# A change to a kernel

A Trainium2 kernel in raw Bass. Each change is traced through the code before it is run; then its result is given, and at the end why.

## The inputs

From the reference program:

~~~python
D_MODEL = 1024
BATCH = 1
SEQ = 1024
DEPTH = 2
CTX_LEN = 256
GRID_W = 64
HGRN_HEADS = 8
HGRN_HEAD_DIM = D_MODEL // HGRN_HEADS
CHUNK = 64
CONV_WIDTH = 3
FFN_HIDDEN = ((8 * D_MODEL + 3 * 256 - 1) // (3 * 256)) * 256
N_HGRN_LAYERS = (DEPTH + 1) // 2
N_CONV_LAYERS = DEPTH // 2
N_MOD = 6
EPS = 1e-6
F_FLOOR = 1e-6
kernel_name = "hybrid_hgrn2_shortconv_dit_trunk"
_drawn_inputs = setup_inputs
def setup_inputs(seed: int = 0) -> dict:
    key = jax.random.key(seed)
    ks = jax.random.split(key, 16)
    d = D_MODEL
    def nrm(k, shape, scale):
        return scale * jax.random.normal(k, shape, jnp.float32)
    return {
        "x": nrm(ks[0], (BATCH, SEQ, d), 1.0),
        "c": nrm(ks[1], (BATCH, d), 1.0),
        "ctx": nrm(ks[2], (BATCH, CTX_LEN, d), 1.0),
        "c_ctx": nrm(ks[3], (d,), 1.0),
        "ada_w": nrm(ks[4], (DEPTH, d, N_MOD * d), 0.5 * d ** -0.5),
        "ada_b": nrm(ks[5], (DEPTH, N_MOD * d), 0.01),
        "norm_w": 1.0 + nrm(ks[6], (DEPTH, 4, d), 0.05),
        "hgrn_w_in": nrm(ks[7], (N_HGRN_LAYERS, d, 5 * d), d ** -0.5),
        "hgrn_w_out": nrm(ks[8], (N_HGRN_LAYERS, d, d), d ** -0.5),
        "hgrn_gnorm": 1.0 + nrm(ks[9], (N_HGRN_LAYERS, HGRN_HEAD_DIM), 0.05),
        "hgrn_lb": 1.0 + nrm(ks[10], (N_HGRN_LAYERS, HGRN_HEADS * HGRN_HEAD_DIM), 0.5),
        "conv_w_in": nrm(ks[11], (N_CONV_LAYERS, d, 3 * d), d ** -0.5),
        "conv_w": nrm(ks[12], (N_CONV_LAYERS, CONV_WIDTH, d), CONV_WIDTH ** -0.5),
        "conv_w_out": nrm(ks[13], (N_CONV_LAYERS, d, d), d ** -0.5),
        "ffn_w_in": nrm(ks[14], (DEPTH, d, 2 * FFN_HIDDEN), d ** -0.5),
        "ffn_w_out": nrm(ks[15], (DEPTH, FFN_HIDDEN, d), FFN_HIDDEN ** -0.5),
    }
def setup_inputs(seed=0):
    import zlib
    import numpy as np
    out = dict(_drawn_inputs(seed))
    spreads = {}
    factors = {'ctx': 37.297, 'c_ctx': 26.881, 'hgrn_gnorm': 8.731}
    for name, (base, spread) in spreads.items():
        noise = np.random.default_rng([zlib.crc32(name.encode()), seed]).standard_normal(out[name].shape)
        drawn = base * np.exp(spread * noise) if base else spread * noise
        out[name] = __import__('jax').numpy.asarray(drawn.astype(out[name].dtype))
    for name, factor in factors.items():
        out[name] = (out[name] * factor).astype(out[name].dtype)
    return out
~~~

## The kernel

This version passes the check below. Parts that the changes do not touch are left out, as marked.

~~~python
from contextlib import ExitStack
import concourse.bass as bass
from concourse import mybir
F32 = mybir.dt.float32
F32R = mybir.dt.float32r
U8 = mybir.dt.uint8
ACT = mybir.ActivationFunctionType
ALU = mybir.AluOpType
P = 128
D = 1024
KB = D // P
SEQ, CTX = 1024, 256
HALF = 512
QUARTER = 256
GRID_W = 64
HEADS = D // P
FFN = 2816
FFN_GROUPS = FFN // (2 * P)
LAT = SEQ // P
# ... lines 20 to 22 left out
LEVELS = 7
EPS = 1e-6
F_FLOOR = 1e-6
FWD, BWD = 0, 1
HEAD_PARTS = (2, 3, 0, 1, 4)
HEAD_PANELS = len(HEAD_PARTS)
# ... lines 29 to 35 left out
N_HEADS = 0
N_HGRN_OUT = N_HEADS + HEADS * HEAD_PANELS
# ... lines 38 to 45 left out
RAW_SLOTS = ((1, 2), (0, 1))
# ... lines 47 to 63 left out
O_HEADS = 0
O_CONV = O_HEADS + 2 * HEADS * HEAD_PANELS
O_END = O_CONV + 6 * KB
SCAN_BANKS = (4, 5)
U_V, U_DIAG, U_LEVEL, U_KF, U_KVF, U_KB, U_KVB, U_O, U_BC = 0, 3, 5, 19, 22, 25, 28, 31, 33
SCAN_USES = 35
# ... lines 70 to 73 left out
SCAN_STEPS = 1 + 5 * LEVELS
# ... lines 75 to 147 left out
def early(half, m):
    return (KB - 1) * half + m if m < KB - 1 else 2 * (KB - 1) + half
# ... lines 150 to 155 left out
def build_trunk(nc, x, ctx, cond, ada, ada_bias, norm_w, lb_raw, gnorm, conv_w,
# ... lines 157 to 159 left out
    def at(name, kib, shape, dt=F32):
        return nc.alloc_sbuf_tensor_at(name, shape, dt, offset=base + int(kib * 1024))
# ... lines 162 to 165 left out
    mix = at("mix", 64, [P, KB, SEQ])
# ... lines 167 to 169 left out
    mix_halves = halves_at("mixed0", (0, 2), (1, 3)), halves_at("mixed1", (0, 2), (1, 4))
    conv_h = halves_at("conv_h", (3, 7), (6, 8))
    def place(name, kib):
# ... lines 173 to 180 stand in the diff
    ada_raws = at("ada_raw", 160, [P, 2, D]), at("conv_ada_raw", 168, [P, 2, D])
    ada_first = at("ada_first", 0, [P, ADA_START, D])
# ... lines 183 to 189 left out
    mod_start = at("mod_start", 184, [P, 4, HALF])
# ... lines 191 to 199 stand in the diff
    xt_slots = tuple(tuple(at(f"xt{f}_{i}", kib, [P, D]) for i, kib in enumerate(kibs))
                     for f, kibs in enumerate(((204, 208, 160, 164), (152, 156, 160, 164))))
# ... lines 202 to 239 left out
    ident = at("ident", 214, [P, P])
# ... lines 241 to 261 left out
    gn = small("gn", 1)
# ... lines 263 to 271 left out
    out_row = small("out_row", D)
# ... lines 273 to 276 left out
    with ctx_mgr:
        psum = ctx_mgr.enter_context(nc.psum_tensor("psum", [P, 8 * HALF], F32))
        names = """panel_loaded0 panel_loaded1 w_hi_done panel_split panel_started
# ... lines 280 to 285 left out
            turned modulated modulated_v h_hi_done h_ready
# ... lines 287 to 293 stand in the diff
            product_full c_copied c_added gate_ready
            x_summed x_hi x_ready x6_summed x6_hi x6_ready""".split()
        S = {n: ctx_mgr.enter_context(nc.semaphore(n)) for n in names}
        scan_sem = [S["scan_f"], S["scan_b"]]
# ... lines 298 to 301 left out
        def bank(i, a=0, b=HALF):
            return psum[:, i * HALF + a:i * HALF + b]
        ada_row_out = [bank(0), bank(1)]
# ... lines 305 to 310 stand in the diff
            if q == CTX_Q:
# ... lines 312 to 349 left out
        def cols_of(half):
            return slice(half * HALF, (half + 1) * HALF)
# ... lines 352 to 368 left out
        def _(sp):
            def small_load(dst, src):
                sp.dma_start(dst, src).then_inc(S["small_loaded"], 16)
            def panel(n, slot, src, late=0):
                if not (isinstance(n, int) and n < 2):
                    sp.wait_ge(S["panel_split"], n - 1)
                sp.dma_start(w_raws[late][:, slot, :], src).then_inc(S[f"panel_loaded{slot}"], 16)
# ... lines 376 to 421 left out
            def stream_load(f, tb):
                src = x[tb] if f == 0 else kept[tb]
                if tb >= 4:
                    sp.wait_ge(S[f"kept{tb % 4}"], 64 * f + 16)
                    sp.wait_ge(S["turned"], T0[2 * f + 1] + 4 * ((tb - 4) // 2 + 1))
                elif f == 1:
                    sp.wait_ge(S[f"kept{tb % 4}"], 64)
                sp.dma_start(xt_slots[f][tb % 4][:, :], src).then_inc(S[f"x_loaded{tb % 4}"], 16)
            def stream_store(sub, tb, src):
                sp.wait_ge(S["x_updated"], LAT * sub + tb + 1)
                sp.dma_start(kept[tb], src).then_inc(S[f"kept{tb % 4}"], 16)
            def streams(f):
                for tb in range(LAT):
                    stream_store(2 * f, tb, xt_slots[f][tb % 4][:, :])
# ... lines 436 to 448 stand in the diff
# ... lines 449 to 452 left out
                def pair_summed(u):
                    sp.wait_ge(S["unit_summed"], summed_after(f, u, M6))
                def units_ready(k):
                    sp.wait_ge(S["unit_ready"], k + FFN_UNITS * f)
# ... lines 457 to 537 left out
        def _(pool):
# ... lines 539 to 558 left out
                                   ).then_inc(S["masks_f32"], 1)
# ... lines 560 to 566 stand in the diff
                pool.tensor_tensor(lo[:, :], raw, hi[:, :], ALU.subtract).then_inc(S["panel_split"], 1)
            def split(n, slot, places, late=0):
                pool.wait_ge(S["panel_started"], n + 1)
                split_to(n, slot, places[slot], late)
            def splits(n0, n1, places, late=0):
                with pool.Fori(n0 // 2, n1 // 2) as i:
                    for slot in range(2):
                        split(i * 2 + slot, slot, places, late)
# ... lines 575 to 597 stand in the diff
                    pool.wait_ge(S[f"raw_loaded{slot}"], count + 16 * (FFN_RAWS // 3) * f)
                def total(unit, up, gate, kind):
                    one, other, op = unit_terms(up, gate, kind)
                    pool.tensor_tensor(unit[2][:, :], one, other, op).then_inc(S["unit_summed"], 1)
                def low(k, unit, src):
                    pool.wait_ge(S["unit_hi"], k + (k0 + 1))
                    pool.tensor_tensor(unit[1][:, :], src, unit[0][:, :], ALU.subtract).then_inc(S["unit_ready"], 1)
# ... lines 605 to 707 left out
        def _(pe):
# ... lines 709 to 714 left out
            def panel_begin(n):
                pe.wait_ge(S["panel_split"], n + 1)
# ... lines 717 to 733 left out
            def turn(inst, t):
# ... lines 735 to 745 left out
                for kk in range(2):
                    for i, block in enumerate(blocks_of(q)):
                        a = kk * QUARTER + i * P
                        mm = pe.matmul(bank(b, a, a + P), chunk(stream(inst, block), 2 * f + kk),
                                       diag_of(inst, block), start=True, stop=True)
                mm.then_inc(S["turned"], 1)
            def conv_first_panels():
                places = conv_first + conv_ring[:1]
                turns_at = {(0, 1): 8, (0, 3): 9, (0, 5): 10, (0, 7): 11, (1, 4): 12, (1, 6): 13, (2, 0): 14, (2, 2): 15}
                for pos, (j, half) in enumerate(((0, 0), (1, 0), (2, 0), (2, 1), (0, 1), (1, 1))):
# ... lines 756 to 760 left out
                    pe.wait_ge(S["gemm_evac"], O_CONV + pos + 1)
                    for kb in range(KB):
# ... lines 763 to 766 left out
                        begin, mm = products(dst, places[j], kb, *conv_half(half, kb), kb == 0, kb == KB - 1)
                        if kb == 0 and half == 0:
                            begin.then_inc(S["panel_started"], 1)
                        if kb == KB - 1:
# ... lines 771 to 781 stand in the diff
                pe.wait_ge(S["ada_step"], g * 8 + 8)
                if not (isinstance(g, int) and g == 0):
                    pe.wait_ge(S["ada_evac"], g)
                for j in range(ADA_GROUP):
                    mm = pe.matmul(ada_out[:, j:j + 1], ada_acc[:, j * P:(j + 1) * P], ones[:, :],
                                   start=True, stop=True)
                mm.then_inc(S["ada_summed"], 1)
            pe.sem_inc(S["scan_full"], SCAN_USES)
            pe.sem_inc(S["panel_started"], 1)
            pe.sem_inc(S["ada_summed"], 1)
            pe.wait_ge(S["consts"], 5)
            def start_products(i):
                g = 2 * i + 1
                pe.wait_ge(S[f"ada_first{g}"], 16)
                for kb in range(KB):
                    mm = pe.matmul(ada_row_out[i], cond_pad[:, kb, :],
# ... lines 798 to 800 left out
            def start_turn(i):
                g = 2 * i + 1
                pe.wait_ge(S["ada_row_evac"], i + 1)
                for j in range(ADA_GROUP):
                    c = 2 * (ADA_GROUP * g + j)
                    mm = pe.matmul(ada_first_out[:, c:c + 2], ada_turn[:, i, j * P:(j + 1) * P], ident[:, 0:2],
# ... lines 807 to 839 left out
            def v_transposes(hh, part):
                if part == 0:
                    pe.wait_ge(S["gemm_evac"], hh * 10 + (4 + O_HEADS + 8))
                    pe.wait_ge(S["ctx_evac"], hh * 3 + (1 + 3))
                transposes(hh, U_V + part, v_t, range(4 * part, min(4 * part + 4, CHUNKS)))
            def diagonal(hh, part):
                pe.wait_ge(S["diag_ready"], hh + 1)
                b = scan_use(hh, U_DIAG + part)
                for c in range(4 * part, 4 * part + 4):
                    mm = pe.matmul(bank(b, (c % 4) * P, (c % 4 + 1) * P), chunk(k_sum, c), chunk(q, c),
                                   start=True, stop=True)
                mm.then_inc(S["scan_full"], 1)
            def level(hh, i, part):
                b = scan_use(hh, U_LEVEL + 2 * i + part)
                pe.wait_ge(S["k_merged"], hh * 4 * LEVELS + 2 * (2 * i + part) + 2)
                for d in (FWD, BWD):
                    pe.wait_ge(scan_sem[d], hh * SCAN_STEPS + (1 if i == 0 else 5 * (i - 1) + 3 + 2 * part))
                for c in range(4 * part, 4 * part + 4):
                    mm = pe.matmul(bank(b, (c % 4) * P, (c % 4 + 1) * P), chunk(k_both, c),
                                   both(q_all, c * P, 1 << i), start=True, stop=True)
                mm.then_inc(S["scan_full"], 1)
            def key_transposes(hh, d, part):
                if part == 0:
                    pe.wait_ge(scan_sem[d], hh * SCAN_STEPS + SCAN_STEPS)
                transposes(hh, (U_KF, U_KB)[d] + part, k[d], state_chunks(d)[4 * part:4 * part + 4])
            def key_values(hh, d, part):
                pe.wait_ge(S["scan_evac"], hh * ACT_EVACS + (ACT_EVACS + 3 + 3 * d + part + 1))
                b = scan_use(hh, (U_KVF, U_KVB)[d] + part)
                for j, c in enumerate(state_chunks(d)[4 * part:4 * part + 4]):
                    mm = pe.matmul(bank(b, j * P, (j + 1) * P), k_tok[:, 4 * part + j, :], v_tok[:, c, :],
                                   start=True, stop=True)
                mm.then_inc(S["scan_full"], 1)
            def outputs(hh, part):
                pe.wait_ge(S["scores_evac"], hh * SCORE_EVACS + 2 * SCORE_EVACS)
                pe.wait_ge(S["last_scores"], hh * 4 + (credit["last_scores"] + 4))
                for d in (FWD, BWD):
                    pe.wait_ge(state_sem[d], hh * STATE_OPS + 2 * STATE_OPS)
                b = scan_use(hh, U_O + part)
                for c in range(4 * part, 4 * part + 4):
                    dst = bank(b, (c % 4) * P, (c % 4 + 1) * P)
                    pe.matmul(dst, v_tok[:, CCH + c, :], scores[:, c, :], start=True, stop=False)
                    pe.matmul(dst, state[FWD][:, c, :], chunk(qd[FWD], c), start=False, stop=False)
                    mm = pe.matmul(dst, state[BWD][:, c, :], chunk(qd[BWD], c), start=False, stop=True)
                mm.then_inc(S["scan_full"], 1)
            def output_sums(hh, part):
                pe.wait_ge(S["o_squared"], hh * 2 + (credit["o_squared"] + part + 1))
                b = scan_use(hh, U_BC + part)
                pe.matmul(bank(b), ones[:, 0:1].broadcast_to([P, P]), o_sq[:, cols_of(part)], start=True, stop=True
                          ).then_inc(S["scan_full"], 1)
            def rows_products(f, dst, place, c, kb, tb, first, last):
                hi, lo = place
                tokens, cols = slice(tb % 4 * P, (tb % 4 + 1) * P), cols_of(c)
                of_hi, of_lo = (part[tb // 4][:, kb, tokens] for part in mix_halves[f])
                begin = pe.matmul(dst, of_hi, hi[:, cols], start=first, stop=False)
                pe.matmul(dst, of_hi, lo[:, cols], start=False, stop=False)
                return begin, pe.matmul(dst, of_lo, hi[:, cols], start=False, stop=last)
            def projection_rows(f, kb, n0, places):
                panel_begin(n0 + kb)
                for tb in range(2):
                    for c in range(2):
                        begin, mm = rows_products(f, bank(2 * tb + c), places[kb], c, kb, tb, kb == 0, kb == KB - 1)
                        if tb == c == 0:
                            begin.then_inc(S["panel_started"], 1)
                        if kb == KB - 1 and c == 1:
                            mm.then_inc(S["proj_full"], 1)
                        yield
            def projection_blocks(sub, inst, places):
                f = sub // 2
# ... lines 908 to 913 stand in the diff
                                                  kb == 0, kb == KB - 1)
# ... lines 915 to 927 stand in the diff
                    pe.wait_ge(S["ctx_evac"], hg * 3 + (ci + 1))
                    for kb in range(KB):
                        _, mm = products(ctx_out, ring[(parity + i) % 2], kb, hc_hi[:, kb, :], hc_lo[:, kb, :],
                                         kb == 0, kb == KB - 1)
                    mm.then_inc(S["ctx_full"], 1)
                def first_pair():
                    for slot in range(2):
                        panel_begin(N_HEADS + slot)
                    for half in range(2):
                        for kb in range(KB):
                            pe.wait_ge(S["h_ready"], 12 * half + 2 * (kb // 2) + 2)
                            for slot in range(2):
                                begin, mm = products(bank(2 * half + slot), ring[slot], kb, h_hi[:, kb, cols_of(half)],
# ... lines 941 to 949 left out
                        if half == 0:
# ... lines 951 to 955 left out
                            turn(0, 16)
                            context_block(1, 1)
# ... lines 958 to 966 stand in the diff
                                first_pair()
                            continue
# ... lines 969 to 972 left out
                    ada_sums(hg)
                it = steps()
# ... lines 975 to 980 stand in the diff
                        v_transposes(hs, part)
                        slots(1)
# ... lines 983 to 1011 left out
            with pe.Fori(0, HEADS // 2 - 1) as i:
                head(i * 2 + 1, 1, i * 2)
# ... lines 1014 to 1025 stand in the diff
                def readers_done(u, l):
# ... lines 1027 to 1177 left out
        def _(act):
            def copy(dst, src, sem, func=ACT.Copy, **kw):
                nc.scalar.activation(dst, src, func, **kw).then_inc(S[sem], 1)
            def constants():
                act.wait_ge(S["consts"], 5)
            def x_norm(inst, block, junk):
                n = D0[inst] + normed(inst).index(block)
                copy(junk[:, :], stream(inst, block), "x_squared", ACT.Square, accum_out=x_squares[:, block:block + 1])
                act.wait_ge(S["x_squared"], n + 1)
                copy(x_std[:, block:block + 1], x_squares[:, block:block + 1], "x_std_done", ACT.Sqrt,
                     scale=1.0 / D, bias=eps[:, 0:1])
            def y_norm(sub, tb, src, junk):
                n = LAT * sub + tb
                copy(junk[:, :], src, "y_squared", ACT.Square, accum_out=y_squares[:, tb:tb + 1])
                act.wait_ge(S["y_squared"], n + 1)
                copy(y_std[:, tb:tb + 1], y_squares[:, tb:tb + 1], "y_std_done", ACT.Sqrt,
                     scale=1.0 / D, bias=eps[:, 0:1])
# ... lines 1195 to 1287 left out
            def first_pair(evacuate_ctx):
                def gates_out(half):
                    for d in (FWD, BWD):
                        act.wait_ge(S["gemm_full"], 2 * half + d + 1)
# ... lines 1292 to 1298 left out
                evacuate_ctx(1, z[BWD][:, 0:CTX])
# ... lines 1300 to 1305 stand in the diff
                    o = hg * 10 + (O_HEADS + 2 * i + half)
                    act.wait_ge(S["gemm_full"], o + 1)
                    copy(dst, bank(2 * ((parity + i) % 2) + half), "gemm_evac", **kw)
                def evacuate_ctx(ci, dst):
                    act.wait_ge(S["ctx_full"], hg * 3 + (ci + 1))
# ... lines 1311 to 1322 left out
                if hs is not None:
                    act.wait_ge(S["gemm_evac"], hs * 10 + (4 + O_HEADS + 4))
                    act.wait_ge(S["ctx_evac"], hs * 3 + 3)
                    act.wait_ge(S["scan_full"], hs * SCAN_USES + SCAN_USES)
# ... lines 1327 to 1330 left out
                    for part in range(3):
                        n = min(4, CHUNKS - 4 * part)
# ... lines 1333 to 1345 stand in the diff
                        act.wait_ge(S["scan_full"], hs * SCAN_USES + (SCAN_USES + U_DIAG + 2))
                    else:
                        act.wait_ge(S["scan_full"], hs * SCAN_USES + (SCAN_USES + U_LEVEL + 2 * i - 2 + part + 1))
                    for d in (FWD, BWD):
                        if i > 0:
                            act.wait_ge(scan_sem[d], hs * SCAN_STEPS + (5 * (i - 1) + 2 + 2 * part))
# ... lines 1352 to 1360 left out
                if hg is not None and hs is not None:
# ... lines 1362 to 1375 stand in the diff
                    merge_keys(3, 1)
                if hg is not None and hs is not None:
                    evacuate_ctx(1, z[BWD][:, 0:CTX])
                merge_level(4)
                if hg is not None:
                    if hs is not None:
                        act.wait_ge(S["scan_full"], hs * SCAN_USES + (SCAN_USES + U_DIAG + 2))
                        act.wait_ge(S["scan_b"], hs * SCAN_STEPS + 1)
                    act.wait_ge(S["head_scaled"], hg + 1)
# ... lines 1385 to 1392 left out
                if hs is not None:
                    b = 1 << LAST
                    for part in range(2):
                        src = bank(scan_bank(U_LEVEL + 2 * LAST + part)).rearrange("p (c t) -> p c t", t=P)
# ... lines 1397 to 1406 stand in the diff
                    for half in range(2):
                        evacuate(3, half, cols(v_t, half, CTX))
                    evacuate_ctx(2, v_t[:, 0:CTX])
                if hs is not None:
                    for part in range(2):
                        b = scan_bank(U_O + part)
                        copy(cols(o_sq, part), bank(b), "o_squared", ACT.Square)
                    for part in range(2):
# ... lines 1415 to 1421 stand in the diff
                        evacuate(4, half, cols(g, half))
            head(0, None, 0)
            with act.Fori(0, HEADS // 2 - 1) as i:
                head(i * 2 + 1, i * 2, 1)
                head(i * 2 + 2, i * 2 + 1, 0)
            head(HEADS - 1, HEADS - 2, 1)
# ... lines 1428 to 1441 stand in the diff
                        for t in range(2 * tb - 6, 2 * tb - 2):
                            turned_raw(inst, t)
# ... lines 1444 to 1455 stand in the diff
                def c_of(u):
                    return c_sets[1 if isinstance(u, int) and u == 1 else 0]
# ... lines 1458 to 1476 left out
# ... lines 1477 to 1483 stand in the diff
                for j in range(2):
# ... lines 1485 to 1613 left out
        def _(dve):
            V = nc.vector
            def tt(dst, a, b, op, sem):
                V.tensor_tensor(dst, a, b, op).then_inc(S[sem], 1)
# ... lines 1618 to 1638 left out
            def x_norm(inst, block):
                n = D0[inst] + normed(inst).index(block)
                c = slice(block, block + 1)
                dve.wait_ge(S["x_std_done"], n + 1)
                V.reciprocal(x_rstd[:, c], x_std[:, c]).then_inc(S["x_rstd_done"], 1)
                dve.wait_ge(S["x_rstd_done"], n + 1)
                i = normed(inst).index(block)
                ring_of = 6 if inst == 0 else 4
                if i >= ring_of:
                    dve.wait_ge(S["turned"], turned_after(inst, normed(inst)[i - ring_of]))
                elif inst > 0:
                    dve.wait_ge(S["turned"], T0[inst])
                V.tensor_scalar(diag_of(inst, block), ident[:, :], x_rstd[:, c], None, ALU.mult
                                ).then_inc(S["diag_done"], 1)
# ... lines 1653 to 1672 left out
            def projection(sub, inst):
                f = sub // 2
                p = LAT * f
                dve.wait_ge(S["row_ready"], sub + 1)
                for tb in range(LAT):
# ... lines 1678 to 1680 left out
                        x_lows(f, 2 * tb - 6, 4)
# ... lines 1682 to 1692 stand in the diff
                dve.wait_ge(S[f"ada_first{2 * i}"], 16)
                for kb in range(KB):
                    src = ada_first[:, ADA_GROUP * 2 * i + kb // 2, (kb % 2) * HALF:(kb % 2 + 1) * HALF]
                    for cond_of in range(2):
                        acc = start_acc[:, i, cond_of, :]
                        weight = silu_cond[:, 2 * kb + cond_of:2 * kb + cond_of + 1]
                        if kb == 0:
                            V.tensor_scalar(acc, src, weight, None, ALU.mult).then_inc(S["start_step"], 1)
# ... lines 1701 to 1753 left out
                        V.tensor_scalar(ada_acc[:, :], src, weight, None, ALU.mult).then_inc(S["ada_step"], 1)
# ... lines 1755 to 1762 left out
            def head(gemm_of, scan_of):
# ... lines 1764 to 1800 left out
                def states(d, part):
                    order = state_chunks(d)
                    for j in range(4 * part, min(4 * part + 4, CHUNKS - 1)):
# ... lines 1804 to 1808 left out
                        def place(s):
                            return state[d][:, first + step * (1 if s == 1 else s - 2), :]
# ... lines 1811 to 1818 left out
                if hs is not None:
# ... lines 1820 to 1827 left out
                    dve.wait_ge(S["sigmoids"], hs * 4 + 4)
                    if hg is not None:
                        scale_of_head()
                    dve.wait_ge(S["gates_done"], hs * 4 + 5)
# ... lines 1832 to 1840 stand in the diff
                        tt(scores[:, 4 * part:4 * part + 4, :], bank(use).rearrange("p (c t) -> p c t", t=P),
                           ident[:, :].unsqueeze(1).broadcast_to([P, 4, P]), ALU.mult, "scores_evac")
# ... lines 1843 to 1850 left out
                    if hg is not None:
                        for a in range(2, ADA_GROUP):
                            ada_rows(hg, a)
# ... lines 1854 to 1864 stand in the diff
                        dve.wait_ge(S["orstd_ready"], hs * 2 + part + 1)
# ... lines 1866 to 1873 left out
            with dve.Fori(0, HEADS // 2 - 1) as i:
# ... lines 1875 to 1885 stand in the diff
                def c_of(u):
                    return c_sets[1 if isinstance(u, int) and u == 1 else 0]
                def add(u, a, b):
# ... lines 1889 to 1897 left out
                def hidden_part(u, block, half):
                    cols = cols_of(half)
                    done = u * 2 + (2 * PAIRS * f + half + 1)
                    up, gate = c_of(u)[:, 2 + half, :], c_of(u)[:, half, :]
                    hi, lo = hidden_of(block)
# ... lines 1903 to 1998 left out
            dve.wait_ge(S["mix_split"], early(0, KB - 1))
# ... lines 2000 to 2006 stand in the diff
            def conv_block(blk, outputs=4):
# ... lines 2008 to 2014 left out
                dve.wait_ge(S["gemm_evac"], blk * 6 + (4 + O_CONV + outputs))
# ... lines 2016 to 2052 left out
        kb, m = w.shape[0] // P, w.shape[1] // parts // P
# ... lines 2054 to 2082 left out
~~~

## The check

Each version is built for the chip and then run in the instruction-level simulator with its race detector on. The run must end, and the outputs must be finite and agree with the reference within bounds. A version can fail by a data race, a semaphore race, a deadlock, NaN or inf, wrong values, a read of memory that it has not written, or a refusal by the build. The simulator fills memory that was never written with NaN and refuses most reads of bytes that still belong to an earlier tile. The race detector takes semaphore waits and drains, with what follows from them, as order. Queue order serves between TensorE's matmuls and transposes, except in the row-tile case below; on another engine it does not order a compute instruction's write after an earlier compute instruction's read, whatever the distance. It also counts as data races, when nothing orders them, two engines on one PSUM bank and 32-partition quadrant, reads included; two matmuls from different row tiles of one tiling mode into one bank and quadrant; and two Pool instructions in which different Q7 cores both read or both write the same 16 partitions, the cores being counted from each operand's start partition. A wait on an engine's compute instruction covers its earlier compute instructions. Most reads of SBUF or PSUM bytes last written under another tensor's name are refused, padding included.

## Change 1, to the kernel above

~~~diff
--- before.py
+++ after.py
@@ -173,8 +173,10 @@
         return at(name + "_hi", kib, [P, D], F32R), at(name + "_lo", kib + 4, [P, D], F32R)
     w_raws = at("w_raw", 168, [P, 2, D]), at("conv_w_raw", 176, [P, 2, D])
     ring = place("w0", 112), place("w1", 120)
-    row_at = {kib: place(f"row_{kib}", kib) for kib in (96, 104, 128, 136, 144, 152)}
-    hgrn_rows = (ring[0], ring[1], row_at[96], row_at[104], row_at[128], row_at[136], row_at[144], row_at[152])
+    row_kib = (112, 96, 104, 160, 120, 128, 136, 168)
+    hgrn_rows = tuple(place(f"hgrn_row{r}", kib) for r, kib in enumerate(row_kib))
+    row_raws = tuple(at(f"hgrn_row{r}_raw", kib + 4, [P, D]) for r, kib in enumerate(row_kib))
+    last_mix = at("last_mix", 30, [P, 2, 16 * HALF])[:, :, 0:HALF]
     conv_ring = place("conv_w0", 144), place("conv_w1", 152)
     conv_first = place("conv_first0", 64), place("conv_first1", 72)
     conv_rows = tuple(place(f"conv_row{i}", kib) for i, kib in enumerate((80, 88, 204, 48, 56, 128, 136, 144)))
@@ -191,9 +193,9 @@
     mod_ffn = at("mod_ffn", 204, [P, 4, HALF])
     modulated = (mod_start, None, mod_ffn, None)
     junk_start = at("junk_start", 200, [P, D])
-    junk_proj = at("junk_proj", 168, [P, D])
+    junk_proj = at("junk_proj0", 144, [P, D]), at("junk_proj1", 168, [P, D])
     junk_ffn = at("junk_ffn", 184, [P, D])
-    proj_scaled = at("proj_scaled", 172, [P, D])
+    proj_scaled = at("proj_scaled0", 148, [P, D]), at("proj_scaled1", 172, [P, D])
     raw_b = at("raw_b0", 64, [P, KB, SEQ]), at("raw_b1", 96, [P, KB, SEQ])
     ys = at("y0", 64, [P, LAT, D]), at("y1", 96, [P, LAT, D])
     xt_end = at("xt_end0", 16, [P, LAT, D]), at("xt_end1", 0, [P, LAT, D])
@@ -287,7 +289,8 @@
             proj_full proj_evac y_scaled x_updated row_full row_ready
             sigmoids gates_done diag_ready scan_f scan_b k_merged scan_full scan_evac scores_evac last_scores state_f state_b
             gate_sig head_scaled gs_ready o_squared o_gated ostd_ready orstd_ready mix_ready mods_ready
-            mix_hi mix_split
+            mix_hi mix_split part_full part_evac fill_done row_loaded0 row_loaded1 row_loaded2 row_loaded3
+            row_loaded4 row_loaded5 row_loaded6 row_loaded7
             hidden_done hidden_hi_done hidden_ready partial_full partial_evac
             conv_done conv_hi conv_lo ada_half0 ada_half1 kept0 kept1 kept2 kept3
             raw_loaded0 raw_loaded1 raw_loaded2 unit_summed unit_hi unit_ready unit_started
@@ -305,6 +308,11 @@
         ada_first_out = bank(3, 0, 2 * ADA_START)
         ctx_out = bank(6, 0, CTX)
         ada_out = bank(7, 0, ADA_GROUP)
+        PARTS = [(tb, c) for tb in (2, 3, 4, 5, 6, 7) for c in range(2)]
+        def part_of(tb, c):
+            return raw_b[0][:, 4 * c:4 * c + 4, tb * P:(tb + 1) * P]
+        def as_blocks(ap):
+            return ap.rearrange("p (k t) -> p k t", t=P)
         def turned_to(low, inst, t):
             q, f = turns(inst)[t]
             rows = slice(2 * f, 2 * f + 2)
@@ -436,13 +444,29 @@
                     if tb in (3, 5):
                         stream_load(f, tb + 1)
                         stream_load(f, tb + 2)
-            for r in range(6):
-                panel(N_HGRN_OUT + r, r % 2, w_hgrn_out[r])
+            def row_load(r):
+                sp.dma_start(row_raws[r][:, :], w_hgrn_out[r]).then_inc(S[f"row_loaded{r}"], 16)
+            sp.wait_ge(S["gemm_full"], O_CONV - 2)
+            sp.wait_ge(S["ctx_full"], 3 * HEADS)
+            for r in range(3):
+                row_load(r)
+            sp.wait_ge(S["ada_step"], 8 * HEADS)
+            row_load(3)
+            sp.wait_ge(S["panel_split"], N_HGRN_OUT)
+            row_load(7)
+            sp.wait_ge(S["gemm_full"], O_CONV)
+            row_load(4)
+            sp.wait_ge(S["sigmoids"], 4 * HEADS)
+            row_load(5)
+            for d in (FWD, BWD):
+                sp.wait_ge(scan_sem[d], (HEADS - 1) * SCAN_STEPS + 1)
+            sp.wait_ge(S["scan_full"], HEADS * SCAN_USES + (U_DIAG + 2))
+            sp.wait_ge(S["gs_ready"], HEADS)
+            row_load(6)
             sp.wait_ge(S["mix_ready"], credit["mix_ready"] + 2 * HEADS)
             for tb in range(2):
                 stream_load(0, tb)
-            for r in range(6, KB):
-                panel(N_HGRN_OUT + r, r % 2, w_hgrn_out[r])
+            sp.wait_ge(S["fill_done"], 4)
             for tb in range(2, 4):
                 stream_load(0, tb)
             def ffn_loads(f, w_in, w_out):
@@ -560,7 +584,7 @@
             def split_to(n, slot, place, late=0):
                 hi, lo = place
                 raw = w_raws[late][:, slot, :]
-                pool.wait_ge(S[f"panel_loaded{slot}"], (n - slot) * 8 + 16)
+                pool.wait_ge(S[f"panel_loaded{slot}"], (n - slot) * 8 + (16 - 64 * late))
                 pool.tensor_tensor(hi[:, :], raw, zero[:, 0:1].broadcast_to([P, D]), ALU.add
                                    ).then_inc(S["w_hi_done"], 1)
                 pool.wait_ge(S["w_hi_done"], n + 1)
@@ -575,23 +599,27 @@
             for slot in range(2):
                 split_to(N_HEADS + slot, slot, ring[slot])
             splits(2, N_HGRN_OUT, ring)
-            def mix_low(half):
+            def mix_low(half, ms):
                 hi, lo = mix_halves[0][0][half], mix_halves[0][1][half]
-                for m in range(KB - 1):
+                for m in ms:
                     pool.wait_ge(S["mix_hi"], early(half, m) + 1)
                     pool.tensor_tensor(lo[:, m, :], mix[:, m, cols_of(half)], hi[:, m, :], ALU.subtract
                                        ).then_inc(S["mix_split"], 1)
-            pool.wait_ge(S["gemm_full"], O_CONV)
-            split_to(N_HGRN_OUT, 0, hgrn_rows[0])
-            mix_low(0)
-            split_to(N_HGRN_OUT + 1, 1, hgrn_rows[1])
-            pool.wait_ge(S["ctx_full"], 3 * HEADS)
-            for r in (2, 3):
-                split_to(N_HGRN_OUT + r, r % 2, hgrn_rows[r])
-            mix_low(1)
-            pool.wait_ge(S["scan_full"], HEADS * SCAN_USES + (U_O + 2))
-            for r in range(4, KB):
-                split_to(N_HGRN_OUT + r, r % 2, hgrn_rows[r])
+            def row_low(r):
+                pool.wait_ge(S["w_hi_done"], N_HGRN_OUT + r + 1)
+                pool.tensor_tensor(hgrn_rows[r][1][:, :], row_raws[r][:, :], hgrn_rows[r][0][:, :], ALU.subtract
+                                   ).then_inc(S["panel_split"], 1)
+            for r in range(4):
+                row_low(r)
+            mix_low(0, range(4))
+            row_low(4)
+            mix_low(0, (4,))
+            row_low(5)
+            mix_low(0, (5,))
+            row_low(6)
+            mix_low(0, (6,))
+            mix_low(1, range(KB - 1))
+            row_low(7)
             def ffn_units(f):
                 k0 = FFN_UNITS * f
                 def raw_ready(slot, count):
@@ -771,11 +799,11 @@
                             mm.then_inc(S["gemm_full"], 1)
                         if (pos, kb) in turns_at:
                             turn(2, turns_at[pos, kb])
-            def out_rows(sub):
+            def out_rows(sub, b=4):
                 pe.wait_ge(S["mods_ready"], 2 * sub + 1)
                 for kb in range(KB):
                     c = sub * KB + kb
-                    mm = pe.matmul(bank(4 + kb // 4, (kb % 4) * P, (kb % 4 + 1) * P),
+                    mm = pe.matmul(bank(b + kb // 4, (kb % 4) * P, (kb % 4 + 1) * P),
                                    out_scale[:, c:c + 1].broadcast_to([P, P]), ident[:, :], start=True, stop=True)
                 mm.then_inc(S["row_full"], 1)
             def ada_sums(g):
@@ -908,6 +936,16 @@
                 pe.wait_ge(S["row_ready"], sub + 1)
                 for tb in range(2, LAT):
                     pe.wait_ge(S["proj_evac"], LAT * (sub // 2) + tb - 1)
+                    if f == 0:
+                        for c in range(2):
+                            dst = bank(2 * (tb % 2) + c)
+                            pe.matmul(as_blocks(dst), ident[:, :], part_of(tb, c), start=True, stop=False)
+                            _, mm = rows_products(f, dst, places[KB - 1], c, KB - 1, tb, False, True)
+                        mm.then_inc(S["proj_full"], 1)
+                        if tb % 2 == 1:
+                            for t in range(4):
+                                turn(inst, 4 * (tb // 2 - 1) + t)
+                        continue
                     for kb in range(KB):
                         for c in range(2):
                             _, mm = rows_products(f, bank(2 * (tb % 2) + c), places[kb], c, kb, tb,
@@ -915,13 +953,31 @@
                         if tb % 2 == 1 and kb % 2 == 1:
                             turn(inst, 4 * (tb // 2 - 1) + kb // 2)
                     mm.then_inc(S["proj_full"], 1)
-            def out_start():
-                for _ in range(16):
-                    yield
+            def fill():
                 pe.wait_ge(S["gemm_evac"], 4 + O_CONV)
-                for kb in range(4):
+                for kb in range(KB - 1):
+                    panel_begin(N_HGRN_OUT + kb)
                     pe.wait_ge(S["mix_split"], early(0, kb) + 1)
-                    yield from projection_rows(0, kb, N_HGRN_OUT, hgrn_rows)
+                    for tb in (2, 3):
+                        for c in range(2):
+                            begin, mm = rows_products(0, bank(2 * (tb % 2) + c), hgrn_rows[kb], c, kb, tb,
+                                                      kb == 0, kb == KB - 2)
+                            if tb == 2 and c == 0:
+                                begin.then_inc(S["panel_started"], 1)
+                            if kb == KB - 2:
+                                mm.then_inc(S["part_full"], 1)
+                            yield
+                out_rows(0, 6)
+                for i, (tb, c) in enumerate(PARTS[4:] + [(0, 0), (0, 1), (1, 0), (1, 1)]):
+                    pe.wait_ge(S["part_evac"], i + 1)
+                    if tb >= 4:
+                        pe.wait_ge(S["mix_split"], early(1, KB - 2) + 1)
+                    for kb in range(KB - 1):
+                        _, mm = rows_products(0, bank(2 * (tb % 2) + c), hgrn_rows[kb], c, kb, tb, kb == 0,
+                                              tb >= 4 and kb == KB - 2)
+                        if kb == KB - 2:
+                            mm.then_inc(S["part_full" if tb >= 4 else "fill_done"], 1)
+                        yield
             def head(gemm_of, parity, scan_of, first=False):
                 hg, hs = gemm_of, scan_of
                 def context_block(i, ci):
@@ -958,9 +1014,8 @@
                             turn(0, 17)
                 def steps():
                     if hg is None:
-                        yield from out_start()
-                        while True:
-                            yield
+                        yield from fill()
+                        return
                     for i in range(HEAD_PANELS):
                         if first and i < 2:
                             if i == 0:
@@ -975,6 +1030,35 @@
                 def slots(n):
                     for _ in range(n):
                         next(it)
+                if hg is None:
+                    for part in range(3):
+                        v_transposes(hs, part)
+                    for part in range(2):
+                        diagonal(hs, part)
+                        slots(3)
+                    for i in range(LEVELS):
+                        for part in range(2):
+                            level(hs, i, part)
+                            slots((4, 4, 3, 3, 3, 3, 3)[i])
+                    slots(3)
+                    for d in (FWD, BWD):
+                        for part in range(3):
+                            key_transposes(hs, d, part)
+                            slots(1)
+                        for part in range(3):
+                            key_values(hs, d, part)
+                            slots(2)
+                    slots(4)
+                    for part in range(2):
+                        outputs(hs, part)
+                        slots(1)
+                    slots(1)
+                    for part in range(2):
+                        output_sums(hs, part)
+                        slots(3)
+                    for _ in it:
+                        pass
+                    return
                 if hs is not None:
                     slots(7)
                     for part in range(3):
@@ -1014,12 +1098,14 @@
                 head(i * 2 + 2, 0, i * 2 + 1)
             head(HEADS - 1, 1, HEADS - 2)
             head(None, 0, HEADS - 1)
-            for kb in range(4, KB):
-                pe.wait_ge(S["mix_split"], early(0, kb) + 1)
-                for _ in projection_rows(0, kb, N_HGRN_OUT, hgrn_rows):
-                    pass
+            panel_begin(N_HGRN_OUT + KB - 1)
             pe.wait_ge(S["mix_split"], 2 * KB)
-            out_rows(0)
+            for tb in range(2):
+                for c in range(2):
+                    begin, mm = rows_products(0, bank(2 * tb + c), hgrn_rows[KB - 1], c, KB - 1, tb, False, True)
+                    if tb == c == 0:
+                        begin.then_inc(S["panel_started"], 1)
+                mm.then_inc(S["proj_full"], 1)
             projection_blocks(0, 1, hgrn_rows)
             def ffn(f):
                 p0, k0 = PARTIALS * f, FFN_UNITS * f
@@ -1300,6 +1386,21 @@
                 for t in range(18, 20):
                     turned(0, t)
                 gates_out(1)
+            def out_row_copy(sub):
+                act.wait_ge(S["row_full"], sub + 1)
+                act.wait_ge(S["x_updated"], LAT * sub)
+                b = 6 if sub == 0 else 4
+                copy(out_row[:, :], psum[:, b * HALF:(b + 2) * HALF], "row_ready")
+            def row_high(r):
+                act.wait_ge(S[f"row_loaded{r}"], 16)
+                copy(hgrn_rows[r][0][:, :], row_raws[r][:, :], "w_hi_done")
+            def mix_highs(half, ms):
+                for m in ms:
+                    copy(mix_halves[0][0][half][:, m, :], mix[:, m, cols_of(half)], "mix_hi")
+            def part_out(i):
+                tb, c = PARTS[i]
+                act.wait_ge(S["part_full"], i + 1)
+                copy(part_of(tb, c), as_blocks(bank(2 * (tb % 2) + c)), "part_evac")
             def head(gemm_of, scan_of, parity):
                 hg, hs = gemm_of, scan_of
                 def evacuate(i, half, dst, **kw):
@@ -1333,13 +1434,15 @@
                         chunks_out(U_V + part, v_tok[:, 4 * part:4 * part + n, :], n)
                     act.wait_ge(S["gemm_evac"], hs * 10 + (4 + O_HEADS + 10))
                     constants()
-                    copy(mix[:, bass.ds(hs, 1), :], g[:, :].unsqueeze(1), "gate_sig", ACT.Sigmoid)
                     if hg is None:
                         act.wait_ge(S["gemm_full"], O_CONV)
                         act.wait_ge(S["mix_ready"], credit["mix_ready"] + 2 * (KB - 1))
-                        for half in range(2):
-                            for m in range(KB - 1):
-                                copy(mix_halves[0][0][half][:, m, :], mix[:, m, cols_of(half)], "mix_hi")
+                        mix_highs(0, range(4))
+                        copy(last_mix, g[:, :].rearrange("p (h t) -> p h t", h=2), "gate_sig", ACT.Sigmoid)
+                        mix_highs(0, range(4, KB - 1))
+                        row_high(4)
+                    else:
+                        copy(mix[:, bass.ds(hs, 1), :], g[:, :].unsqueeze(1), "gate_sig", ACT.Sigmoid)
                 def merge_keys(i, part):
                     if i == 0:
                         act.wait_ge(S["gates_done"], hs * 4 + 5)
@@ -1362,14 +1465,25 @@
                     for half in range(2):
                         evacuate(0, half, cols(z[FWD], half, CTX))
                 merge_level(0)
+                if hg is None:
+                    row_high(5)
                 if hg is not None and hs is not None:
                     evacuate_ctx(0, z[FWD][:, 0:CTX])
                 merge_level(1)
+                if hg is None:
+                    row_high(6)
+                    mix_highs(1, range(3))
                 if hg is not None and hs is not None:
                     evacuate(1, 0, cols(z[BWD], 0, CTX))
                 merge_level(2)
+                if hg is None:
+                    mix_highs(1, range(3, KB - 1))
                 if hs is not None:
                     merge_keys(3, 0)
+                if hg is None:
+                    row_high(7)
+                    for i in range(4):
+                        part_out(i)
                 if hg is not None and hs is not None:
                     evacuate(1, 1, cols(z[BWD], 1, CTX))
                 if hs is not None:
@@ -1397,10 +1511,19 @@
                         for d in (FWD, BWD):
                             rows, cs = slice(K_HALF[d] * b, K_HALF[d] * b + b), slice(Q_HALF[d] * b, Q_HALF[d] * b + b)
                             copy(scores[rows, 4 * part:4 * part + 4, cs], src[rows, :, cs], "last_scores")
+                    if hg is None:
+                        out_row_copy(0)
+                        for i in (4, 5):
+                            part_out(i)
                     for part in range(3):
                         key_tokens(FWD, part)
+                    if hg is None:
+                        part_out(6)
                     for part in range(3):
                         key_tokens(BWD, part)
+                    if hg is None:
+                        for i in (7, 8, 9):
+                            part_out(i)
                 if hg is not None:
                     if hs is not None:
                         act.wait_ge(S["scan_full"], hs * SCAN_USES + (SCAN_USES + U_V + 3))
@@ -1415,7 +1538,13 @@
                         b = scan_bank(U_BC + part)
                         act.activation(cols(o_sq, part), bank(b), ACT.Sqrt, bias=eps[:, 0:1], scale=1.0 / P
                                        ).then_inc(S["ostd_ready"], 1)
+                if hg is None:
+                    for i in (10, 11):
+                        part_out(i)
                 if hg is not None:
+                    if isinstance(hg, int) and hg == HEADS - 1:
+                        for r in range(4):
+                            row_high(r)
                     if hs is not None:
                         act.wait_ge(S["gs_ready"], hs + 1)
                     for half in range(2):
@@ -1428,14 +1557,11 @@
             head(None, HEADS - 1, 0)
             for half in range(2):
                 act.wait_ge(S["mix_ready"], credit["mix_ready"] + 2 * (KB - 1) + half + 1)
-                copy(mix_halves[0][0][half][:, KB - 1, :], mix[:, KB - 1, cols_of(half)], "mix_hi")
-            def out_row_copy(sub):
-                act.wait_ge(S["row_full"], sub + 1)
-                act.wait_ge(S["x_updated"], LAT * sub)
-                copy(out_row[:, :], psum[:, 4 * HALF:6 * HALF], "row_ready")
+                copy(mix_halves[0][0][half][:, KB - 1, :], last_mix[:, half, :], "mix_hi")
             def projection(sub, inst):
                 f = sub // 2
-                out_row_copy(sub)
+                if f == 1:
+                    out_row_copy(sub)
                 act.wait_ge(S["mods_ready"], 2 * inst)
                 for tb in range(LAT):
                     if tb >= 3 and tb % 2 == 1:
@@ -1444,12 +1570,12 @@
                         x_highs(f, 2 * tb - 6, 4)
                     if tb > 0:
                         act.wait_ge(S["x_updated"], LAT * sub + tb)
-                        x_norm(inst, tb - 1, junk_proj)
+                        x_norm(inst, tb - 1, junk_proj[f])
                     if tb in (4, 6):
                         for k in (tb - 4, tb - 3):
                             first_high(f, k)
                     act.wait_ge(S["proj_full"], LAT * f + tb + 1)
-                    y_norm(sub, tb, psum[:, 2 * (tb % 2) * HALF:2 * (tb % 2 + 1) * HALF], junk_proj)
+                    y_norm(sub, tb, psum[:, 2 * (tb % 2) * HALF:2 * (tb % 2 + 1) * HALF], junk_proj[f])
             def ffn(f):
                 k0, sub = FFN_UNITS * f, 2 * f
                 inst = sub + 1
@@ -1477,7 +1603,7 @@
                 first_high(f, 4)
                 copy_m2(0, 0)
                 act.wait_ge(S["x_updated"], LAT * sub + LAT)
-                x_norm(inst, LAT - 1, junk_proj)
+                x_norm(inst, LAT - 1, junk_proj[f])
                 copy_m4(0, 1)
                 first_high(f, 5)
                 x_highs(f, 12, 2)
@@ -1682,11 +1808,11 @@
                     if tb > 0:
                         x_norm(inst, tb - 1)
                     dve.wait_ge(S[f"x_loaded{tb % 4}"], (16, 64)[f] + 16 * (tb // 4 + 1))
-                    V.scalar_tensor_tensor(proj_scaled[:, :], psum[:, 2 * (tb % 2) * HALF:2 * (tb % 2 + 1) * HALF],
+                    V.scalar_tensor_tensor(proj_scaled[f][:, :], psum[:, 2 * (tb % 2) * HALF:2 * (tb % 2 + 1) * HALF],
                                            y_scale(sub, tb), out_row[:, :], ALU.mult, ALU.mult
                                            ).then_inc(S["proj_evac"], 1)
                     dve.wait_ge(S["proj_evac"], p + tb + 1)
-                    tt(slot[:, :], slot[:, :], proj_scaled[:, :], ALU.add, "x_updated")
+                    tt(slot[:, :], slot[:, :], proj_scaled[f][:, :], ALU.add, "x_updated")
                 x_norm(inst, LAT - 1)
             dve.wait_ge(S["silu_done"], 1)
             for i in range(2):
@@ -1832,9 +1958,14 @@
                     tt(k_sum[:, :], lat(k[FWD]), lat(k[BWD]), ALU.add, "diag_ready")
                     q_and_totals(FWD)
                     q_and_totals(BWD)
-                    own = mix[:, bass.ds(hs, 1), :]
+                    if hg is None:
+                        own, gate = last_mix, g[:, :].rearrange("p (h t) -> p h t", h=2)
+                        halves_of = [last_mix[:, part:part + 1, :] for part in range(2)]
+                    else:
+                        own, gate = mix[:, bass.ds(hs, 1), :], g[:, :].unsqueeze(1)
+                        halves_of = [own[:, :, part * HALF:(part + 1) * HALF] for part in range(2)]
                     dve.wait_ge(S["gate_sig"], hs + 1)
-                    V.scalar_tensor_tensor(own, own, gn[:, 0:1], g[:, :].unsqueeze(1), ALU.mult, ALU.mult
+                    V.scalar_tensor_tensor(own, own, gn[:, 0:1], gate, ALU.mult, ALU.mult
                                            ).then_inc(S["gs_ready"], 1)
                     for part in range(2):
                         use = scan_bank(U_DIAG + part)
@@ -1854,11 +1985,11 @@
                     dve.wait_ge(S["gs_ready"], hs + 1)
                     for part in range(2):
                         use = scan_bank(U_O + part)
-                        half = own[:, :, part * HALF:(part + 1) * HALF]
+                        half = halves_of[part]
                         dve.wait_ge(S["o_squared"], hs * 2 + (credit["o_squared"] + part + 1))
                         tt(half, bank(use).unsqueeze(1), half, ALU.mult, "o_gated")
                     for part in range(2):
-                        half = own[:, :, part * HALF:(part + 1) * HALF]
+                        half = halves_of[part]
                         dve.wait_ge(S["ostd_ready"], hs * 2 + (credit["ostd_ready"] + part + 1))
                         rstd = o_sq[:, part * HALF:(part + 1) * HALF]
                         V.reciprocal(rstd, rstd).then_inc(S["orstd_ready"], 1)
@@ -1875,11 +2006,11 @@
                 head(i * 2 + 1, i * 2)
                 head(i * 2 + 2, i * 2 + 1)
             head(HEADS - 1, HEADS - 2)
-            head(None, HEADS - 1)
             dve.wait_ge(S["ada_evac"], HEADS)
             tt(out_scale[:, 0:KB], mods[:, 2 * KB:3 * KB], nw[:, KB:2 * KB], ALU.mult, "mods_ready")
             weigh(in_scale[:, KB:2 * KB], mods[:, 4 * KB:5 * KB], nw[:, 2 * KB:3 * KB], "mods_ready")
             tt(out_scale[:, KB:2 * KB], mods[:, 5 * KB:6 * KB], nw[:, 3 * KB:4 * KB], ALU.mult, "mods_ready")
+            head(None, HEADS - 1)
             def ffn(f):
                 p0 = PARTIALS * f
                 y, xt = ys[f], xt_end[f]
@@ -2000,7 +2131,7 @@
             for half in range(2):
                 dve.wait_ge(S["mix_hi"], early(half, KB - 1) + 1)
                 hi, lo = mix_halves[0][0][half], mix_halves[0][1][half]
-                tt(lo[:, KB - 1, :], mix[:, KB - 1, cols_of(half)], hi[:, KB - 1, :], ALU.subtract, "mix_split")
+                tt(lo[:, KB - 1, :], last_mix[:, half, :], hi[:, KB - 1, :], ALU.subtract, "mix_split")
             dve.wait_ge(S["mods_ready"], 3)
             projection(0, 1)
             ffn(0)
~~~

### Trace

1. The diff, in order.
 - `hgrn_rows` move to 112, 96, 104, 160, 120, 128, 136 and 168 KiB. `row_raws` lie on each low half (kib+4). `last_mix` is at 30 KiB.
 - `junk_proj` and `proj_scaled` become pairs: 144/148 for f=0, 168/172 for f=1.
 - New semaphores `part_full`, `part_evac`, `fill_done`, `row_loaded0..7`. `part_of` views `raw_b[0]`.
 - SP: eight `row_load` calls behind staged waits; streams 2 and 3 wait for `fill_done`.
 - Pool: `split_to` subtracts 64 when late; `row_low` and `mix_low` are interleaved.
 - PE: `out_rows(0, 6)`, `fill`, a separate last head, and identity matmuls in `projection_blocks`.
 - ACT: `row_high`, `mix_highs`, `part_out`, an earlier `out_row_copy`.
 - DVE: `last_mix` replaces mix row 7; the `mods_ready` block precedes the last head.

2. Does `last_mix` hit live bytes? Its block stride is 16*512*4 = 32 KiB, so it uses 30..32 and 62..64. `mix_halves[0]` has slots (0,2),(1,3); with 16 KiB each, lo halves are 16..32 and 48..64, and row 7 of each is exactly those 2 KiB. ACT writes it after `gemm_full` O_CONV=80. The final DVE subtract writes `lo[:, 7, :]` over its own input, element for element. The hi copy and the subtract both read under the name `last_mix`. The shapes [P,2,512] and [P,1,512] match `gate` and `bank(use).unsqueeze(1)`. Closed.

3. Are the rows loaded into free bytes?
 - Row 0 (112, ring[0]): head 7 has parity 1, so panel i=3 uses ring[0] and i=4 ring[1]. `gemm_full` 78 and `ctx_full` 24 end ring[0]'s readers.
 - Rows 1, 2 (96, 104): the old code released these at `ctx_full` 24 too.
 - Row 3 (160..168, `ada_raw`): `ada_step` 64 is the last read of group 7.
 - Row 7 (168..176, `w_raw`): `panel_split` 40 ends Pool's reads of panels 0..39.
 - Row 4 (120): `gemm_full` 80.
 - Rows 5, 6 (128, 136) rest on `sigmoids` 32, then on scan steps, diagonals and `gs_ready`. The placements there are left out.
 Each `row_high` waits for its load, so its hi bytes follow the same waits.

4. Can `w_hi_done` be met by the wrong engine? Pool's panel 39 waits for 40, and ACT now increments the same semaphore in head 7, after a load gated only by `gemm_full` 78 and `ctx_full` 24. Those do not order panel 39's split. ACT's program position matters: `row_high(0..3)` follows the two Sqrt copies of head 6's `U_BC` banks. If PE issued `panel_begin(39)` before the second `output_sums(6)`, then `panel_split` 40 precedes ACT's increment. Head 6's scan is spread over head 7's slots, and `output_sums` is the last scan use. The slot counts there are left out. What is printed leans to ordered, without proving it.

5. Do the conv panel counts still match? Eight rows no longer use `panel_loaded`, four per slot, so 64 is missing. Panel 48 waits for 48*8+16-64 = 336 = 21 loads, which is 20 head loads plus its own. It agrees. `panel_started` still gains eight: seven in `fill`, one at the end.

6. Does `fill` run out under `next(it)`? It yields 28 + 12*7 = 112. The head takes 6, 46, 3, 18, 4, 2, 1 and 6, which is 86. The rest drain in the final loop.

7. Deadlock between PE slots and ACT?
 - kb=4 starts at slot 17 and needs row 4, done before any merge.
 - kb=5 starts at slot 21, after level(1,1). `row_high(5)` precedes merge_level(1).
 - kb=6 starts at 25, after level(2,0). `row_high(6)` precedes merge_level(2), and its load needs only diagonals, scan starts and `gs_ready`.
 - Slot 29 needs `part_evac` 1 and `mix_split` 14. ACT does `mix_highs(1, ...)` and `part_out(0)` before merge_keys(3,1), while PE passed slot 28 before level(3,0).
 - Slot 57 needs evac 5: `part_out(4)` precedes `key_tokens(FWD)`. Slot 71 needs evac 7: `part_out(6)` precedes `key_tokens(BWD)`. Slot 78 needs evac 8, slot 85 evac 9, both before `o_squared`.
 - ACT's `part_out(9)` needs `part_full` 10 at slot 70, before `outputs`. `part_out(11)` needs slot 84, after `output_sums(1)`.
 No cycle.

8. Do parts overwrite mix while it is read? `raw_b0` and mix share 64..96. Parts 0..3 cover tokens 256..511. Their completing matmul waits for `mix_split` 7, hence for Pool's and ACT's reads of half 0. Parts for tb>=4 wait for 14. ACT's write after its own earlier read is thus ordered by ACT to Pool to PE to ACT, not by queue. Row 7 of mix is no longer used by this head.

9. Banks. Items 4..11 reuse the bank of the part four earlier, and `part_evac` i+1 matches. tb 0 and 1 wait for evacuations 9..12. Each group starts once. The Trainium skill (PSUM) says a start clears bits in its whole bank and quadrants; only one group is open per bank. Scan work uses banks 4 and 5. `out_rows(0, 6)` uses 6 and 7: `gemm_evac` 84 covers ctx's last evacuation, and `mods_ready` 1 follows `ada_evac` 8. PE waits for `row_ready` before its projection turns.

10. The identity matmul: fp32 `ident` and [P,4,128] part into a 512-column bank, start=True, then kb=7 with stop. The sum is complete. It reads under `raw_b0`, the name ACT wrote. Turns follow tb=5 for tokens 256..511, whose parts were already read by PE, so later raw writes are ordered.

11. Can DVE's early wait on `ada_evac` 8 hang? ACT's row copies in head 7 wait for `ada_step` 64, which DVE produces in head(7,6), before that wait. The evacuation's own place is left out; nothing printed puts it behind DVE's last head.

12. Streams 2 and 3 go to 160 and 164, the bytes of row 3. `fill_done` 4 follows all reads of rows 0..6, since `projection_blocks` uses only `places[KB - 1]`. `junk_proj0` and `proj_scaled0` fill 144..152, which the old row 6 held after the scan; DVE and ACT reach them after `proj_full`. Whether an early ffn load targets 144 before the last junk use is in left-out lines.

13. Forecast: counts, slots, bank reuse and the aliased parts agree. The riskiest new access is the `part_out` write over mix, closed for parts 0..3 by `mix_split` 7 and for tb>=4 by `pe.wait_ge(S["mix_split"], early(1, KB - 2) + 1)`. Residual risk is the shared `w_hi_done` and unseen placements, so a race would be the likeliest failure; a pass is forecast.

Verdict before the run: it passes the check (chance of passing: 66 in 100).

### Result

The version passed the check. It also gave the right result on a Trainium2 chip.

## Why change 1 passed

A near version failed with a data race:

~~~text
RaceCondition: Single-core race (core 0)
WRITE(xt0_2_145) without proper synchronization with prior op READ(hgrn_row3_hi_76) which is PE instruction #4029, but this WRITE is only synchronized with PE instructions through #4017. The current op is SDMA packets on HWDGE queue of SP (qSPDynamicHW) engines 0,1,2,3,4,5,6,7,8,9,10,11,12,13,14,15 (#97 on engine 0).
Prior Instruction I-5606 :  PE Matmult out=[dt.float32@psum_set+512:[[4096, 128], [1, 512]]] in=[dt.float32r@hgrn_row3_hi_76_set+512:[[1024, 128], [1, 512]], dt.float32r@mixed0_lo0_54_set+1536:[[4096, 128], [1, 128]]] start_tensor_calc=False stop_tensor_calc=False tile_size=(128, 128) tile_position=(0, 0) 
[cut]
~~~

From that version to this one:

~~~diff
--- before.py
+++ after.py
@@ -467,5 +467,5 @@
             for tb in range(2):
                 stream_load(0, tb)
-            sp.wait_ge(S["fill_done"], 1)
+            sp.wait_ge(S["fill_done"], 4)
             for tb in range(2, 4):
                 stream_load(0, tb)
~~~

The tightest place is the reuse of row 3. `row_kib` puts `hgrn_rows[3]` at 160, so its hi half fills 160 to 164 KiB and its lo half 164 to 168. `xt_slots` for f=0 puts streams 2 and 3 at 160 and 164.

`fill` ends with items (0,0), (0,1), (1,0), (1,1). Each reads rows 0 to 6 and adds one to `fill_done` at `kb == KB - 2`. `sp.wait_ge(S["fill_done"], 4)` therefore covers the last item. Later, `projection_blocks` for f=0 reads only `places[KB - 1]`, as does the final tb 0 and 1 work.

The near version waited for 1, which covers only (0,0). Its message names the write of `xt0_2` against a PE read of `hgrn_row3_hi`. The operands fit item (0,1): PSUM +512 is bank 1, the weight offset 512 is c=1, and 1536 in `mixed0_lo0` is kb=3 at tb 0. That product is the item's twelfth, and 4029 minus 4017 is 12, so #4017 is likely the last matmul of (0,0).

The deciding rule comes from the check's text and the message: the overwrite needs a semaphore wait that covers the last reader. The changed line supplies it.

The trace in hindsight. The forecast was right. Step 12 decided it: "`fill_done` 4 follows all reads of rows 0..6". Recounts agree: 112 yields, 86 taken by the last head, 336 = 21 loads, and the slots 57, 71, 78 and 85. 

Step 13 ranked the `part_out` write over mix as riskiest, while the known break was at the wait of step 12. Step 4 left the shared `w_hi_done` open; the pass settles it for the simulator only. Steps 3, 11 and 12 left placements, the `ada_evac` position and ffn loads on left-out lines, and the pass settles these likewise. Step 2 inferred the slots of `halves_at`, and step 10 the tokens of the turns, whose definitions are left out.

To carry over. When a load reuses the bytes of a matmul operand that a run of work items reads, count the increments up to the last item that reads it and compare that count with the load's wait.
